# A change to a kernel

A Trainium2 kernel in raw Bass. Each change is traced through the code before it is run; then its result is given, and at the end why.

## The inputs

From the reference program:

~~~python
D_MODEL = 1024
BATCH = 1
SEQ = 256
DEPTH = 2
GRID_W = 64
CTX_LEN = 256
LN_EPS = 1e-5
D_CONV = 512
CONV_WIDTH = 31
N_Q_HEADS = 8
N_KV_HEADS = 2
HEAD_DIM = 64
WINDOW = 128
BLOCK = 128
ROPE_BASE = 10000.0
D_ATTN = N_Q_HEADS * HEAD_DIM
D_KV = N_KV_HEADS * HEAD_DIM
N_MLSTM_HEADS = 4
MLSTM_HEAD_DIM = 128
D_MLSTM = N_MLSTM_HEADS * MLSTM_HEAD_DIM
CHUNK = 64
N_GATE_COLS = 2 * 2 * N_MLSTM_HEADS
N_BRANCHES = 3
IN_SPLITS = (2 * D_CONV, D_ATTN, D_KV, D_KV, D_MLSTM, D_MLSTM, D_MLSTM, D_MLSTM, N_GATE_COLS, N_BRANCHES * D_MODEL)
D_IN = 2 * D_CONV + D_ATTN + 2 * D_KV + 4 * D_MLSTM + N_GATE_COLS + N_BRANCHES * D_MODEL
N_EXPERTS = 16
N_GROUPS = 4
EXPERTS_PER_GROUP = N_EXPERTS // N_GROUPS
TOP_K = 2
D_EXPERT = 512
kernel_name = "hybrid_conv_swa_mlstm_moe_dit"
_drawn_inputs = setup_inputs
def setup_inputs(seed: int = 0) -> dict:
    key = jax.random.key(seed)
    ks = iter(jax.random.split(key, 40))
    f32 = jnp.float32
    def nrm(shape, scale):
        return jax.random.normal(next(ks), shape, f32) * scale
    D = D_MODEL
    beta = (8.0 * DEPTH) ** -0.25
    f_bias = jnp.linspace(3.0, 6.0, N_MLSTM_HEADS, dtype=f32)
    ig_b = nrm((DEPTH, 2, N_MLSTM_HEADS), 0.1)
    fg_b = f_bias + nrm((DEPTH, 2, N_MLSTM_HEADS), 0.1)
    return {
        "x": nrm((BATCH, SEQ, D), 1.0),
        "c": nrm((BATCH, D), 1.0),
        "ctx": nrm((BATCH, CTX_LEN, D), 1.0),
        "c_ctx": nrm((D,), 1.0),
        "ln_in_g": 1.0 + nrm((D,), 0.02),
        "ln_in_b": nrm((D,), 0.02),
        "w_router": nrm((D, N_EXPERTS), D ** -0.5),
        "b_router": nrm((N_EXPERTS,), 0.01),
        "w_mod": nrm((DEPTH, D, 6 * D), D ** -0.5),
        "b_mod": nrm((DEPTH, 6 * D), 0.02),
        "w_in": nrm((DEPTH, D, D_IN), D ** -0.5),
        "conv_w": nrm((DEPTH, CONV_WIDTH, D_CONV), CONV_WIDTH ** -0.5),
        "conv_b": nrm((DEPTH, D_CONV), 0.02),
        "conv_ln_g": 1.0 + nrm((DEPTH, D_CONV), 0.02),
        "conv_ln_b": nrm((DEPTH, D_CONV), 0.02),
        "w_a_out": nrm((DEPTH, D_CONV, D), D_CONV ** -0.5),
        "attn_sink": nrm((DEPTH, N_Q_HEADS), 0.5),
        "w_b_out": nrm((DEPTH, D_ATTN, D), D_ATTN ** -0.5),
        "mlstm_gate_b": jnp.stack([ig_b, fg_b], axis=2),
        "mlstm_norm_g": 1.0 + nrm((DEPTH, D_MLSTM), 0.02),
        "w_c_out": nrm((DEPTH, D_MLSTM, D), D_MLSTM ** -0.5),
        "w_out": nrm((DEPTH, D, D), beta * D ** -0.5),
        "ln1_g": 1.0 + nrm((DEPTH, D), 0.02),
        "ln1_b": nrm((DEPTH, D), 0.02),
        "moe_w_gu": nrm((DEPTH, N_EXPERTS, D, 2 * D_EXPERT), D ** -0.5),
        "moe_w_dn": nrm((DEPTH, N_EXPERTS, D_EXPERT, D), beta * D_EXPERT ** -0.5),
        "ln2_g": 1.0 + nrm((DEPTH, D), 0.02),
        "ln2_b": nrm((DEPTH, D), 0.02),
    }
def setup_inputs(seed=0):
    import zlib
    import numpy as np
    out = dict(_drawn_inputs(seed))
    spreads = {}
    factors = {'conv_b': 6.042,
     'conv_ln_g': 7.382,
     'conv_ln_b': 8.0,
     'attn_sink': 22.82,
     'mlstm_norm_g': 7.351}
    for name, (base, spread) in spreads.items():
        noise = np.random.default_rng([zlib.crc32(name.encode()), seed]).standard_normal(out[name].shape)
        drawn = base * np.exp(spread * noise) if base else spread * noise
        out[name] = __import__('jax').numpy.asarray(drawn.astype(out[name].dtype))
    for name, factor in factors.items():
        out[name] = (out[name] * factor).astype(out[name].dtype)
    return out
~~~

## The kernel

This version passes the check below. Parts that the changes do not touch are left out, as marked.

~~~python
from contextlib import ExitStack
import numpy as np
import concourse.bass as bass
from concourse import mybir
F32 = mybir.dt.float32
ALU = mybir.AluOpType
ACT = mybir.ActivationFunctionType
AX_X = mybir.AxisListType.X
P = 128
D = 1024
KD = D // P
DEPTH = 2
S_LAT, S_CTX = 256, 256
T = S_LAT + S_CTX
TT = T // P
# ... lines 16 to 19 left out
NH, MH = 4, 128
WINDOW, GRID_W, ROPE_BASE = 128, 64, 10000.0
NE, NG, EPG, DE, TOP_K = 16, 4, 4, 512, 2
# ... lines 23 to 27 left out
NEG = -1e30
NS = 6
SLOT = KD * 256
# ... lines 31 to 44 left out
def token_tiles(layer):
    return TT if layer < DEPTH - 1 else S_LAT // P
def attention_groups(layer):
    return [(qt, g) for qt in range(token_tiles(layer)) for g in range(NKV)]
def attention_pairs(layer):
    return [(qt, g, p) for qt, g in attention_groups(layer) for p in range(2)]
def attention_steps(layer):
    return len(attention_pairs(layer)) + 3
def key_range(qt):
    return (0, T) if qt < S_LAT // P else (S_LAT, T)
# ... lines 55 to 76 left out
    return MOD_SPREAD.get(spot) if layer == 0 else None
def scan_ranges(s, d, n):
    lat, ctx = (0, 2 * P), None
    if s == 0:
        full = [(P, 2 * P)] if d == 0 else []
    elif s == 1:
        full = [] if d == 0 else [(0, P)]
    elif s == 2:
        full = [lat, (3 * P, 4 * P)] if d == 0 else [lat]
    else:
        full = [lat] if d == 0 else [lat, (2 * P, 3 * P)]
    return [r for r in full if r[1] <= n]
def scan_tiles(t, d):
    return [s for s in range(TT) if s == t or any(a <= t * P < b for a, b in scan_ranges(s, d, T))]
def joined(ranges):
    out = []
    for a, b in sorted(ranges):
        if out and out[-1][1] == a:
            out[-1] = (out[-1][0], b)
        else:
            out.append((a, b))
    return out
def blocks(layer):
    tokens = token_tiles(layer) * P
    return (TOP_K * tokens - NE) // CAP + NE
# ... lines 102 to 107 stand in the diff
    if which:
        return k % 2 == 1 or (tiles > 2 and h == 0)
    return h == 0
def fixed_bank(key):
    if key[0] == "S":
        return 2 * (key[2] % 2) + key[3]
    if key[0] == "PT":
        return 4 + key[3]
    if key[0] == "PV" or key == ("modt", 1):
        return 6
    if key[0] == "table":
        return 3
    if key == ("modt", 3):
        return 5
    if key[0] == "kq":
        return key[3]
    if key[0] == "bm" or key == ("modt", 2):
        return 4
    if key[0] == "hv":
        return 5 + key[3]
    if key[0] == "mo" and key[2] == 1:
        return 4 + key[3]
    return None
def psum_order():
    order = [("c",), ("prep",)]
    order += [("tr1", 0, 0, k) for k in range(KD // 2)]
    order += [("tr1", 0, 1, k) for k in range(2)] + [("modt", 0)]
    for l in range(DEPTH):
        nt = token_tiles(l)
        order += [("tr1", l, 0, k) for k in range(KD // 2) if l]
        order += [("tr1", l, 1, k) for k in range(2, KD // 2) if l == 0]
        for j in range(CT):
            order += [("val", l, j), ("gate", l, j)]
            order += [("tr1", l, 1, k) for k in range(KD // 2) if l and j == 0]
# ... lines 142 to 149 left out
        order += [("S", l, i, u) for i in range(2) for u in range(2)]
        order += [("mo", l, 1, h) for h in range(nt // 2)]
        n = len(attention_pairs(l))
        for i in range(attention_steps(l)):
            order += [("S", l, i, u) for u in range(2)] if 2 <= i < n else []
# ... lines 155 to 172 left out
        for h in range(nt // 2):
            order += [("tr2", l, h, k) for k in range(KD // 2)]
            order += [("nat", l, 0, c) for c in range(2)] if h else []
            order += [("router", l, h)]
        order += [("scores", l)]
        order += [("nat", l, t, c) for t in range(nt // 2 - 1, nt) for c in range(2)]
# ... lines 179 to 191 left out
def route_constants():
    p = np.arange(P)[:, None]
    blocks_from = np.broadcast_to(CAP * np.arange(MAX_BLOCKS + 1)[None, :], (P, MAX_BLOCKS + 1))
    places = np.broadcast_to(np.arange(S_LAT)[None, :], (P, S_LAT))
# ... lines 196 to 200 left out
def host_constants():
    nf = DH // 4
    inv = ROPE_BASE ** (-np.arange(nf, dtype=np.float32) / np.float32(nf))
    pos = np.arange(S_LAT)
# ... lines 205 to 212 left out
    q = np.arange(S_LAT).reshape(2, P, 1)
    k = np.arange(T).reshape(1, 1, T)
    band = np.where((np.abs(q - k) <= WINDOW) | (k >= S_LAT), 0.0, NEG).astype(np.float32).transpose(1, 0, 2)
# ... lines 216 to 221 left out
    return {
# ... lines 223 to 228 left out
        "k_rope": np.stack([cos, sin], 1).astype(np.float32),
        "k_band": np.ascontiguousarray(band),
        "k_tri": np.ascontiguousarray(tri),
    }
def build(nc, a, out):
    order, place = psum_order()
    with ExitStack() as ctx:
        def sb(name, shape):
            return ctx.enter_context(nc.sbuf_tensor(name, shape, F32))
        H = sb("H", [P, TT, D])
        uT = sb("uT", [P, KD, T])
        ring = sb("ring", [P, NS, SLOT])
        arena = sb("arena", [P, KD, T])
        upad = sb("upad", [P, CT, 2, S_LAT + 2 * PAD])
        convT = sb("convT", [P, CT, T])
        qkT = sb("qkT", [P, 6, T])
        v_tok = sb("v_tok", [P, TT, NKV * DH])
        mqk = sb("mqk", [P, 8, T])
        mv_tok = sb("mv_tok", [P, TT, NH, MH + 1])
        mo_tok = sb("mo_tok", [P, TT, NH, MH])
        yab = sb("yab", [P, 8, T])
        wgate = sb("wgate", [P, KD, 32])
        gate_select = sb("gate_select", [P, P])
        wrouter = sb("wrouter", [P, KD, 32])
# ... lines 253 to 259 stand in the diff
        smallT = sb("smallT", [P, DEPTH, N_MOD + 12])
        cT = sb("cT", [P, KD, MOD_AT + 32])
        select = sb("select", [P, 32])
        lnT = sb("lnT", [P, 2 * DEPTH, 2, KD])
        fold = sb("fold", [P, 2 * DEPTH, 2, KD, 2])
        cwT = sb("cwT", [P, DEPTH, CT, TAPS])
        modT = sb("modT", [P, DEPTH, N_MOD, 2])
        gate_bias = sb("gate_bias", [P, DEPTH])
        sink = sb("sink", [P, DEPTH, NQ])
        norm_g = sb("norm_g", [P, DEPTH, NH * MH])
        b_router = sb("b_router", [P, NE])
        negM_tok = sb("negM_tok", [64, T])
        gate_cols = sb("gate_cols", [P, 8, 64])
        eps = sb("eps", [P, 1])
        table_row = sb("table_row", [P, 1])
        ones_row = sb("ones_row", [64, T])
        ones_blk = sb("ones_blk", [P, NE])
        st = sb("st", [P, TT, 12])
        mv = sb("mv", [P, TT, 2])
        sd = sb("sd", [P, TT])
        rstd = sb("rstd", [P, TT])
        neg_sink = sb("neg_sink", [P, DEPTH, NQ])
        den = sb("den", [P, 3, 2])
        hstat = sb("hstat", [P, 4, TT * NH])
        per_head = hstat[:, :, :].rearrange("p a b -> p (a b)")
# ... lines 285 to 309 left out
        us = nc.dram_tensor("us", [T, D], F32).ap()
        ys = nc.dram_tensor("ys", [T * TOP_K * QUAD, D // QUAD], F32).ap()
# ... lines 312 to 322 left out
        y_tok = [buf.rearrange("p a b -> p (a b)")[:, u * 2 * D:(u + 1) * 2 * D] for buf in (arena[:, :, :], yab[:, :, :])
# ... lines 324 to 339 left out
        o += 2 * TT
        r_place = routing[:, o:o + 2 * TT].rearrange("p (c t) -> p c t", c=2)
        o += 2 * TT
        table = routing[:, o:o + 3 * MAX_BLOCKS]
        o += 3 * MAX_BLOCKS
        no_row = routing[:, o:o + MAX_BLOCKS]
        o += MAX_BLOCKS
        x_row_f, y_row_f = routing[:, o:o + MAX_BLOCKS], routing[:, o + MAX_BLOCKS:o + 2 * MAX_BLOCKS]
        assert o + 2 * MAX_BLOCKS <= 7 * T
        w_slot = table[:, 2 * MAX_BLOCKS:3 * MAX_BLOCKS]
        route_row = mqk[:, 7, 0:MAX_BLOCKS + 1 + S_LAT + 6 * TT + 1 + MAX_BLOCKS + QUAD * TT - 1]
        o = MAX_BLOCKS + 1
        block_from, latent_row = route_row[:, 0:o], route_row[:, o:o + S_LAT]
        place_row, place_in_block = latent_row[:, 0:P], latent_row[:, 0:CAP]
        o += S_LAT
        r_told = route_row[:, o:o + 6 * TT].rearrange("p (c t s) -> p c t s", c=2, s=3)
        o += 6 * TT
        quarter_row, block_ids, block_ends = route_row[:, o:o + 1], route_row[:, o + 1:o + 1 + MAX_BLOCKS], route_row[:, o + 1 + MAX_BLOCKS:]
        x_blk = convT[:, :, :].rearrange("p a b -> p (a b)").rearrange("p (u d) -> p u d", u=2)
        xT_blk = mo_tok[:, :, :, :].rearrange("p a b c -> p (a b c)").rearrange("p (u k t) -> p u k t", u=2, k=KD)
        y_blk = qkT[:, 0, :].rearrange("p (u c) -> p u c", u=2)
        to_token = qkT[:, 1, :].rearrange("p (u t) -> p u t", u=2)
        g2_last = upad[:, :, :, :].rearrange("p a b c -> p (a b c)")[:, D:2 * D]
        silu_blk = qkT[:, 2, 0:2 * P].rearrange("p (u c) -> p u c", u=2)
        gated_blk = qkT[:, 2, 2 * P:4 * P].rearrange("p (u c) -> p u c", u=2)
# ... lines 365 to 370 stand in the diff
            return (ln_g, ln_b) if w % 2 == 0 else g_rows
        g_rows = [qkT[:, 4:6, :].rearrange("p a b -> p (a b)"),
                  upad[:, :, :, :].rearrange("p a b c -> p (a b c)")[:, 0:D]]
        tri_buf = upad[:, :, :, :].rearrange("p a b c -> p (a b c)")[:, 0:2 * TT * P]\
            .rearrange("p (u s t) -> p u s t", u=2, s=TT)
        r_cover = convT[0:1, 0:2, :].rearrange("p a b -> p (a b)")[:, 0:MAX_BLOCKS * NE].rearrange("p (b e) -> p b e", e=NE)
        mod_rows = upad[:, :, :, :].rearrange("p a b c -> p (a b c)")[:, 2 * TT * P:2 * TT * P + 512]
        upad_flat = upad[:, :, :, :].rearrange("p a b c -> p (a b c)")
        probs_buf = [[upad_flat[:, 0:T], upad_flat[:, T:2 * T]], [arena[:, 4, :], arena[:, 7, :]]]
        rden_buf = upad_flat[:, 3 * T:3 * T + 2 * P]
        pT_buf = [convT[:, :, :], arena[:, 0:4, :]]
        router_rows = upad[:, :, :, :].rearrange("p a b c -> p (a b c)")[:, 2 * TT * P:2 * TT * P + T]
        hacc = convT[:, :, :].rearrange("p t (h d) -> p t h d", h=NH)
        hsq = arena[:, 0:TT, :].rearrange("p t (h d) -> p t h d", h=NH)
        yc = qkT
        sig = mqk
        psum = [ctx.enter_context(nc.psum_tensor(f"psum{b}", [P, 512], F32)) for b in range(BANKS)]
        def sem(name):
            return ctx.enter_context(nc.semaphore(name))
        ready = [sem(f"psum_ready{b}") for b in range(ROTATED)]
        drained = [sem(f"psum_drained{b}") for b in range(ROTATED)]
        mod_used, mod_kept = sem("modulation_half_used"), sem("modulation_rows_kept")
        loaded = [sem(f"slot_loaded{s}") for s in range(NS)]
        c_rows_loaded, rows_loaded = sem("c_rows_loaded"), sem("small_rows_loaded")
        setup_loaded = sem("setup_loaded")
# ... lines 396 to 398 left out
        ln_loaded = sem("ln_rows_loaded")
        wgate_loaded = sem("wgate_loaded")
        wgate_cleared = sem("wgate_cleared")
        consts_set = sem("consts_set")
        c_ready = sem("c_ready")
        h_ready = sem("h_ready")
        ln_var, ln_std = sem("ln_var"), sem("ln_std")
        conv_ready, sq_ready, scaled_ready, ya_ready = (sem("conv_ready"), sem("conv_squares"), sem("conv_scaled"),
                                                        sem("ya_ready"))
        rope_ready = sem("rope_ready")
        yb_done = sem("attention_done")
        gate_x, gate_l, gate_m, gate_em = sem("gate_negabs"), sem("gate_softplus"), sem("gate_m"), sem("gate_exp_m")
        rden_kept = sem("reciprocal_rows_kept")
        s_ready, p_exp, rden_ready = sem("scores_max_ready"), sem("probs_exp"), sem("reciprocals_ready")
        tri_ready, forward_ready = sem("tri_ready"), sem("forward_weights_ready")
        hc_ready, hsq_ready, hvar, hstd, hn_ready = (sem("head_centered"), sem("head_squares"), sem("head_var"),
                                                     sem("head_std"), sem("head_normed"))
        merged_ready = sem("merged_ready")
        out_gates_ready = sem("output_gates_ready")
        G_BANK, D_BANK, H_BANK, X_BANK = (0, 1), (2, 3), (4, 5), (6, 7)
        quads_ready = [sem(f"quad_transposes_ready{i}") for i in range(2)]
        quads_drained = [sem(f"quad_transposes_drained{i}") for i in range(2)]
        up_drained = sem("block_up_drained")
        silu_ready = sem("block_silu_ready")
        hidT_ready, hidT_drained = sem("block_hidden_transposed"), sem("block_hidden_drained")
# ... lines 424 to 429 stand in the diff
        us_stored = [sem(f"token_rows_stored{t}") for t in range(TT)]
        route_row_loaded, routed = sem("routing_constants_loaded"), sem("slot_rows_ready")
        y_stored = [sem(f"block_output_stored{u}") for u in range(2)]
        picked, counted, told_ready = sem("choices_ready"), sem("slots_ready"), sem("slots_told")
        first_told = sem("first_quad_told")
        to_token_ready, block_added = sem("block_to_token_ready"), sem("block_added_to_tokens")
        gathered = [sem(f"outputs_gathered{t}") for t in range(TT)]
        dve_chain, act_chain, out_sent = sem("dve_chain"), sem("act_chain"), sem("out_sent")
        def bank(*key):
            return psum[place[key][0]]
        def wait_ready(eng, *key):
            eng.wait_ge(ready[place[key][0]], place[key][1] + 1)
        def wait_bank(pe, *key):
            if place[key][1] > 0:
                pe.wait_ge(drained[place[key][0]], place[key][1])
        def wait_drained(eng, *key):
            eng.wait_ge(drained[place[key][0]], place[key][1] + 1)
        def ready_of(*key):
            return ready[place[key][0]]
        def drained_of(*key):
            return drained[place[key][0]]
        blk_base = [sum(n_blocks[:l]) for l in range(DEPTH)]
        quad_base = [sum(n_quads[:l]) for l in range(DEPTH)]
        def up_bank(l, b):
            return psum[G_BANK[b % 2]][:, 0:2 * P]
# ... lines 455 to 471 left out
        def slot8(s):
            return ring[:, s, :].rearrange("p (k n) -> p k n", k=KD)
        def slot4(s):
            return ring[:, s, :].rearrange("p (k n) -> p k n", k=FT)
        def slot_wide(s):
            return ring[:, s, :].rearrange("p (k n) -> p k n", k=4)
        stream = []
        for l in range(DEPTH):
            nt = token_tiles(l)
# ... lines 481 to 520 left out
            for x in range(NS):
                stream.append((("expert", l, x), w_used[2 * x + 1], blk_base[l] + n_blocks[l]))
        index = {key: n for n, (key, _, _) in enumerate(stream)}
        def slot_of(*key):
            return index[key] % NS
        def wait_slot(eng, *key):
            n = index[key]
            layers_before = sum(index[("expert", l, 0)] < n for l in range(DEPTH))
            eng.wait_ge(loaded[n % NS], 32 * (n // NS + 1 - layers_before))
        block = ctx.enter_context(nc.Block())
        setup, small, first_small = [], [], []
        def row_pairs():
# ... lines 533 to 548 left out
            setup.append((rope[:, :, :], a["k_rope"]))
            setup.append((before[:, :], a["k_before"]))
            setup.append((band[:, :, :], a["k_band"]))
# ... lines 552 to 565 left out
        def _(sp):
            def load(key):
                s = index[key] % NS
# ... lines 569 to 576 left out
                elif kind == "a":
# ... lines 578 to 580 left out
                elif kind in ("v", "kk"):
                    c0 = C_V if kind == "v" else C_K
                    pairs = [(w8[:, 4 * g:4 * g + 4, 0:P], win[l][:, 4 * g:4 * g + 4, c0:c0 + P]) for g in range(2)]
                elif kind in ("q", "mqk", "mv", "mo"):
                    c0 = {"q": C_Q, "mqk": C_MQ, "mv": C_MV, "mo": C_MO}[kind] + 256 * key[2]
                    pairs = [(w8[:, 4 * g:4 * g + 4, :], win[l][:, 4 * g:4 * g + 4, c0:c0 + 256]) for g in range(2)]
                elif kind in ("bga", "bgb", "bgc"):
                    c0 = C_BG + "abc".index(kind[2]) * D + 256 * key[2]
                    pairs = [(w8[:, 4 * g:4 * g + 4, :], win[l][:, 4 * g:4 * g + 4, c0:c0 + 256]) for g in range(2)]
                elif kind == "yab":
                    c = slice(256 * key[2], 256 * key[2] + 256)
                    pairs = [(w8[:, 4 * g:4 * g + 4, :], wbr[l][g][:, :, c]) for g in range(2)]
                elif kind == "yc":
                    c = slice(256 * key[2], 256 * key[2] + 256)
                    pairs = [(w8[:, 2 * g:2 * g + 2, :], wbr[l][2][:, 2 * g:2 * g + 2, c]) for g in range(2)]
                elif kind == "out":
                    c = slice(256 * key[2], 256 * key[2] + 256)
                    pairs = [(w8[:, 4 * g:4 * g + 4, :], wout[l][:, 4 * g:4 * g + 4, c]) for g in range(2)]
                for dst, src in pairs:
                    sp.dma_start(dst, src).then_inc(loaded[s], 16)
            def load_when_free(key):
                n = index[key]
                if key == ("a", 1, 0):
                    for t in range(2):
                        sp.wait_ge(gathered[t], 16)
                if n >= NS:
                    sp.wait_ge(stream[n - NS][1], stream[n - NS][2])
                load(key)
            def expert_parts(l):
                gu = a["moe_w_gu"][l].rearrange("e (p k) n -> k e p n", k=KD)
                dn = a["moe_w_dn"][l].rearrange("e (x p) n -> x e p n", x=FT)
                return [gu[x] for x in range(KD)] + [dn[x] for x in range(FT)]
            def stage_first_parts(l):
                wait_ready(sp, "yb", l, KD - 1)
# ... lines 615 to 620 stand in the diff
                    n = index[("expert", l, x // 2)]
                    if x % 2 == 0:
                        sp.wait_ge(stream[n - NS][1], stream[n - NS][2])
                    sp.dma_start(ring[:, n % NS, (x % 2) * D:(x % 2 + 1) * D], parts[x][0]).then_inc(w_loaded[x], 16)
# ... lines 625 to 631 stand in the diff
                        elif x == 8:
                            sp.wait_ge(quads_ready[1], quad_base[l] + 1)
                            for t in range(nt):
                                sp.wait_ge(us_stored[t], 16 * (l + 1))
                        sp.dma_start(staging[x], parts[x][e]).then_inc(w_staged[x], 16)
            for dst, src in first_small:
                sp.dma_start(dst, src).then_inc(c_rows_loaded, 16)
            keys = [key for key, _, _ in stream]
            at = 0
            while at < len(keys):
                key = keys[at]
                l = key[1]
                if key[0] == "expert":
                    load_expert(l)
                    at += NS
                else:
                    load_when_free(key)
                    at += 1
                    if key == ("out", l, 3):
                        stage_first_parts(l)
            for t in range(2):
                sp.wait_ge(h_ready, sum(NORM_TILES) - 1 + t)
                sp.dma_start(out[0, t * P:(t + 1) * P, :], H[:, t, :]).then_inc(out_sent, 16)
            sp.wait_ge(out_sent, 32)
            for u in range(2):
                sp.wait_ge(quad_loaded[u], 16 * quads_before(DEPTH, u))
            for x in range(NX):
                sp.wait_ge(w_loaded[x], 16 * NE * DEPTH)
        @block.gpsimd
        def _(pool):
# ... lines 662 to 666 left out
            def dispatch_and_collect(l):
                nt, nb, nquad = token_tiles(l), n_blocks[l], n_quads[l]
# ... lines 669 to 671 left out
                for t in range(nt):
                    for h in range(2):
                        wait_drained(pool, "nat", l, t, h)
# ... lines 675 to 702 left out
                for b in range(nb):
                    if l:
# ... lines 705 to 708 left out
                        continue
# ... lines 710 to 721 left out
            for tile, (name, n) in enumerate((("x", S_LAT // P), ("ctx", S_CTX // P))):
                pool.dma_start(H[:, 2 * tile:2 * tile + 2, :],
# ... lines 724 to 730 left out
            for l in range(DEPTH):
# ... lines 732 to 736 left out
                pool.wait_ge(hn_ready, l + 1)
                pool.dma_start(route_row, a["k_route"]).then_inc(route_row_loaded, 16)
                wait_drained(pool, "out", l, 3, token_tiles(l) // 2 - 1)
# ... lines 740 to 747 left out
        pairs_done = [0, len(attention_pairs(0))]
        groups_done = [0, len(attention_groups(0))]
        @block.tensor
        def _(pe):
# ... lines 752 to 771 left out
            for l in range(DEPTH):
                nt = token_tiles(l)
# ... lines 774 to 796 left out
                def transposes(which, h, first=0, last_k=KD // 2):
                    pe.wait_ge(h_ready, 2 * (norm_halves(2 * l + which) + h + 1))
                    for k in range(first, last_k):
                        key = ("tr2" if which else "tr1", l, h, k)
                        wait_bank(pe, *key)
                        for i in range(4):
                            t, c = 2 * h + i % 2, 2 * k + i // 2
                            last = nc.tensor.transpose(bank(*key)[:, i * P:(i + 1) * P], H[:, t, c * P:(c + 1) * P],
# ... lines 805 to 820 left out
                def inputs_ready(h):
                    for k in range(KD // 2):
                        wait_drained(pe, "tr1", l, h, k)
                def by_channel(w, cols, width, *key):
                    wait_bank(pe, *key)
                    for k in range(KD):
                        if key == ("val", l, 0) and k % 2 == 0:
                            for h in range(width // 256):
                                wait_drained(pe, "tr1", l, h, k // 2)
# ... lines 830 to 864 left out
                for t in range(5):
                    wait_drained(pe, "qk", l, t)
                    wait_bank(pe, "perm", l, t)
                    done(mm(bank("perm", l, t)[:, 0:S_LAT], perm[:, :], qkT[:, t, 0:S_LAT]), "perm", l, t)
# ... lines 869 to 873 left out
                def by_token(kind, c, tiles):
                    wait_slot(pe, kind, l, c)
                    w = slot8(slot_of(kind, l, c))
                    for h in range(tiles // 2):
# ... lines 878 to 885 left out
                        elif c == 0:
# ... lines 887 to 899 left out
                pairs, groups = attention_pairs(l), attention_groups(l)
                pe.wait_ge(rope_ready, 6 * (l + 1))
                def scores(i):
                    qt, g, p = pairs[i]
                    k0, k1 = key_range(qt)
                    for u in range(2):
                        wait_bank(pe, "S", l, i, u)
                    for u in range(2):
                        r = slice(DH * u, DH * u + DH)
                        done(mm(bank("S", l, i, u)[:, k0:k1], qkT[r, 2 * g + p, qt * P:(qt + 1) * P],
                                qkT[r, 4 + g, k0:k1]), "S", l, i, u)
# ... lines 911 to 971 left out
                def weighted_values(i):
# ... lines 973 to 977 left out
                    for half in range(nt // 2):
                        wait_bank(pe, "hv", l, i, half)
                        for t in (2 * half, 2 * half + 1):
                            tiles = scan_tiles(t, d)
                            for s in tiles:
                                o = (t % 2) * (MH + 1)
                                last = mm(bank("hv", l, i, half)[:, o:o + MH + 1],
                                          w_buf[:, 4 * (i % 2) + s, t * P:(t + 1) * P],
                                          mv_tok[:, s, h, :], s == tiles[0], s == tiles[-1])
# ... lines 987 to 1007 left out
                pe.wait_ge(hn_ready, l + 1)
# ... lines 1009 to 1056 left out
                def natural(t):
                    for c in range(2):
                        wait_bank(pe, "nat", l, t, c)
                        for k in range(4):
                            last = nc.tensor.transpose(bank("nat", l, t, c)[:, k * P:(k + 1) * P],
                                                       uT[:, 4 * c + k, t * P:(t + 1) * P], ident[:, :])
                        done(last, "nat", l, t, c)
# ... lines 1064 to 1105 left out
                def first_quad():
                    pe.wait_ge(first_told, l + 1)
                    for t in range(nt):
                        for c in range(2):
                            wait_drained(pe, "nat", l, t, c)
# ... lines 1111 to 1149 left out
                def part(x):
                    return ring[:, index[("expert", l, x // 2)] % NS, (x % 2) * D:(x % 2 + 1) * D]
                def up(b, pieces, loads):
                    for k in pieces:
                        pe.wait_ge(w_loaded[k], loads)
# ... lines 1155 to 1160 left out
                def hidden_transposes(b):
# ... lines 1162 to 1166 left out
                    elif b >= 2:
# ... lines 1168 to 1170 left out
                def down(b, loads):
# ... lines 1172 to 1174 left out
                    elif b >= 2:
                        pe.wait_ge(down_drained, b - 1)
                    for x in range(FT):
                        pe.wait_ge(w_loaded[KD + x], loads)
# ... lines 1179 to 1229 left out
        def _(act):
# ... lines 1231 to 1245 left out
            for l in range(DEPTH):
                nt = token_tiles(l)
# ... lines 1248 to 1256 left out
                def modulate(which, h, k):
                    key = ("tr2" if which else "tr1", l, h, k)
# ... lines 1259 to 1287 left out
                def natural(t):
                    for c in range(2):
                        wait_ready(act, "nat", l, t, c)
                        f(u_nat[:, t, :].rearrange("p (k r) -> p r k", k=KD)[:, c * 64:(c + 1) * 64, :],
                          bank("nat", l, t, c)[:, :].rearrange("p (r k) -> p r k", k=KD), ACT.Copy)\
                            .then_inc(drained_of("nat", l, t, c), 1)
# ... lines 1294 to 1308 left out
                for t in range(5):
                    wait_ready(act, "perm", l, t)
                    f(arena[:, t // 2, (t % 2) * S_LAT:(t % 2 + 1) * S_LAT], bank("perm", l, t)[:, 0:S_LAT], ACT.Copy)\
# ... lines 1312 to 1317 left out
                def values(c):
                    for h in range(TT // 2):
                        wait_ready(act, "mv", l, c, h)
                        key = ("mv", l, c, h)
                        f(mv_tok[:, 2 * h:2 * h + 2, 2 * c:2 * c + 2, 0:MH],
# ... lines 1323 to 1331 left out
                values(0)
# ... lines 1333 to 1335 left out
                values(1)
# ... lines 1337 to 1348 left out
                pairs = attention_pairs(l)
                def probs(i):
# ... lines 1351 to 1353 left out
                    for u in range(2):
                        f(probs_buf[i % 2][u][:, k0:k1], bank("S", l, i, u)[:, k0:k1], ACT.Exp, scale=A_SCALE,
                          bias=a_neg[:, i % 4, u:u + 1], accum_out=a_sum[:, (i // 2) % 2, 2 * p + u:2 * p + u + 1])\
                            .then_inc(drained_of("S", l, i, u), 1)
# ... lines 1358 to 1488 left out
        def _(dve):
# ... lines 1490 to 1500 left out
            v.memset(mv_tok[:, :, :, MH:MH + 1], 1.0)
            v.memset(ones_blk[:, :], 1.0)
            link(v.memset(ones_row[:, :], 1.0))
            link(v.memset(cT[:, :, :], 0.0))
            wait_ready(dve, "c")
            v.tensor_copy(cT[:, :, MOD_AT:MOD_AT + 2], bank("c")[:, 0:16].rearrange("p (c k) -> p k c", c=2))\
                .then_inc(drained_of("c"), 1)
            def statistics(t):
                v.bn_stats(st[:, t, 0:6], H[:, t, 0:512])
                link(v.bn_stats(st[:, t, 6:12], H[:, t, 512:1024]))
                return v.bn_aggr(mv[:, t, :], st[:, t, :])
            def norm_half(w, h):
                pair = (2 * h, 2 * h + 1)
                for t in pair:
                    last = statistics(t)
                last.then_inc(ln_var, 1)
                dve.wait_ge(ln_std, norm_halves(w) + h + 1)
                link(v.reciprocal(rstd[:, 2 * h:2 * h + 2], sd[:, 2 * h:2 * h + 2]))
                for t in pair:
                    v.tensor_scalar(H[:, t, :], H[:, t, :], mv[:, t, 0:1], rstd[:, t:t + 1], ALU.subtract, ALU.mult)\
                        .then_inc(h_ready, 1)
            def gain_and_bias(w, t):
                l, which = divmod(w, 2)
                g_row, b_row = ln_rows_of(w)
                dve.wait_ge(ln_loaded, 32 * (w + 1))
                wait_ready(dve, "tr2" if which else "tr1", l, t // 2, KD // 2 - 1)
# ... lines 1527 to 1533 stand in the diff
                    dve.wait_ge(rows_used, w + 1)
            def fold_norm(w):
                l, which = divmod(w, 2)
                sh, sc = (SH1, SC1) if which == 0 else (SH2, SC2)
                scale, shift = modT[:, l, sc:sc + KD, :], modT[:, l, sh:sh + KD, :]
                g, b = (lnT[:, w, i, :].unsqueeze(2).broadcast_to([P, KD, 2]) for i in range(2))
                v.tensor_tensor(fold[:, w, 0, :, :], scale, g, ALU.mult)
                link(v.tensor_tensor(fold[:, w, 1, :, :], scale, b, ALU.mult))
                v.tensor_tensor(fold[:, w, 1, :, :], fold[:, w, 1, :, :], shift, ALU.add).then_inc(folded, 1)
            for h in range(TT // 2):
                dve.wait_ge(x_loaded[h], 16)
                norm_half(0, h)
            wait_ready(dve, "prep")
            prep = bank("prep")
            v.tensor_copy(lnT[:, :, :, :], prep[:, 384:384 + 32 * DEPTH].rearrange("p (w i k) -> p w i k", w=2 * DEPTH, i=2))
            v.tensor_copy(smallT[:, :, :], prep[:, 0:120].rearrange("p (l c) -> p l c", l=DEPTH))
            v.tensor_copy(cwT[:, :, :, :], prep[:, 136:136 + 8 * TAPS].rearrange("p (l j w) -> p l j w", l=DEPTH, j=CT))\
                .then_inc(drained_of("prep"), 1)
            wait_drained(dve, "prep")
            for sc in (SC1, SC2):
                last = v.tensor_scalar(smallT[:, :, sc:sc + KD], smallT[:, :, sc:sc + KD], 1.0, None, ALU.add)
            link(last)
            for l in range(DEPTH):
                nt = token_tiles(l)
                n = nt * P
# ... lines 1559 to 1573 left out
                    wait_drained(dve, "modt", 0)
                    fold_norm(0)
                def modulate(which):
                    dve.wait_ge(folded, 2 * l + which + 1)
                    tiles = nt if which else TT
                    for h in range(tiles // 2):
                        for k in range(KD // 2):
                            if on_scalar(which, h, k, tiles):
                                continue
                            key = ("tr2" if which else "tr1", l, h, k)
                            wait_ready(dve, *key)
                            for c in range(2):
                                x = 2 * k + c
                                last = v.tensor_scalar(uT[:, x, h * 256:(h + 1) * 256], bank(*key)[:, c * 256:(c + 1) * 256],
                                                       fold[:, 2 * l + which, 0, x, h:h + 1],
                                                       fold[:, 2 * l + which, 1, x, h:h + 1], ALU.mult, ALU.add)
                            last.then_inc(drained_of(*key), 1)
                modulate(0)
                v.memset(upad[:, :, :, 0:PAD], 0.0)
                link(v.memset(upad[:, :, :, PAD + S_LAT:], 0.0))
                for j in range(CT):
                    wait_ready(dve, "val", l, j)
                    wait_drained(dve, "gate", l, j)
                    v.tensor_tensor(upad[:, j, 0:streams, PAD:PAD + S_LAT],
                                    bank("val", l, j)[:, 0:n].rearrange("p (s t) -> p s t", s=streams),
# ... lines 1599 to 1605 stand in the diff
                    .then_inc(drained_of("igs", l), 1)
                wait_drained(dve, "igs", l)
                cv = convT[:, :, :].rearrange("p j (s t) -> p j s t", s=2)
                for w in range(TAPS):
                    for j in range(CT):
                        src = upad[:, j, 0:streams, w:w + S_LAT]
                        if w == 0:
                            last = v.tensor_scalar(cv[:, j, 0:streams], src, cwT[:, l, j, 0:1],
                                                   smallT[:, l, N_MOD + j:N_MOD + j + 1], ALU.mult, ALU.add)
                        else:
                            last = v.scalar_tensor_tensor(cv[:, j, 0:streams], src, cwT[:, l, j, w:w + 1],
                                                          cv[:, j, 0:streams], ALU.mult, ALU.add)
                    if w < TAPS - 1:
                        link(last)
                last.then_inc(conv_ready, 1)
                for t in range(5):
                    wait_drained(dve, "perm", l, t)
                    partner = arena[:, t // 2, (t % 2) * S_LAT:(t % 2 + 1) * S_LAT]
                    v.tensor_tensor(partner, partner, rope[:, 1, :], ALU.mult)
                    link(v.tensor_tensor(qkT[:, t, 0:S_LAT], qkT[:, t, 0:S_LAT], rope[:, 0, :], ALU.mult))
                    v.tensor_tensor(qkT[:, t, 0:S_LAT], qkT[:, t, 0:S_LAT], partner, ALU.add).then_inc(rope_ready, 1)
                dve.wait_ge(rope_ready, 6 * l + 5)
                v.tensor_copy(qkT[64:128, 5, :], qkT[64:128, 4, :])
                link(v.tensor_copy(qkT[0:64, 5, :], qkT[64:128, 4, :]))
                v.tensor_copy(qkT[64:128, 4, :], qkT[0:64, 4, :]).then_inc(rope_ready, 1)
# ... lines 1631 to 1636 left out
                def reorder(dst, src, back):
                    lat, ctx_ = (slice(0, S_LAT), slice(S_LAT, T))
                    rev_lat, rev_ctx = slice(S_LAT - 1, None, -1), slice(T - 1, S_LAT - 1, -1)
# ... lines 1640 to 1667 left out
                pairs, groups = attention_pairs(l), attention_groups(l)
# ... lines 1669 to 1671 left out
                def maxima(i):
# ... lines 1673 to 1675 left out
                    for u in range(2):
                        wait_ready(dve, "S", l, i, u)
                        s = bank("S", l, i, u)
                        if k0 == 0:
                            far = slice((1 - qt) * P, (2 - qt) * P)
                            link(v.tensor_tensor(s[:, far], s[:, far], band[:, qt, far], ALU.add))
# ... lines 1682 to 1753 left out
                for i in range(len(UNITS) + 1):
# ... lines 1755 to 1757 left out
                    elif i % 2 == 0:
# ... lines 1759 to 1790 left out
                v.tensor_tensor(hv, hv, mo_tok[:, 0:nt], ALU.mult).then_inc(hn_ready, 1)
# ... lines 1792 to 1805 left out
                for h in range(nt // 2):
                    for c in range(4):
# ... lines 1808 to 1813 left out
                        hh = H[:, 2 * h:2 * h + 2, c * 256:(c + 1) * 256]
# ... lines 1815 to 1912 left out
                for c in range(2):
                    v.scalar_tensor_tensor(in_place[:, c, 0:nt, :],
                                           r_place[:, c, 0:nt].unsqueeze(2).broadcast_to([P, nt, CAP]), float(CAP),
                                           place_in_block.unsqueeze(1).broadcast_to([P, nt, CAP]), ALU.add, ALU.is_equal)
                    last = v.tensor_tensor(told[:, c, 0:nt, :, :],
                                           in_block[:, c, 0:nt, :].unsqueeze(2).broadcast_to([P, nt, 3, MAX_BLOCKS]),
                                           r_told[:, c, 0:nt, :].unsqueeze(3).broadcast_to([P, nt, 3, MAX_BLOCKS]), ALU.mult)
                last.then_inc(told_ready, 1)
                dve.wait_ge(quads_ready[1], quad_base[l] + 1)
                v.tensor_copy(xT_blk[:, 0, 4:8, :], psum[X_BANK[1]][:, :].rearrange("p (k t) -> p k t", k=4))\
                    .then_inc(quads_drained[1], 1)
                wait_ready(dve, "table", l)
                v.tensor_copy(table, bank("table", l)[:, 0:3 * MAX_BLOCKS]).then_inc(drained_of("table", l), 1)
                wait_drained(dve, "table", l)
                link(v.tensor_scalar(no_row, table[:, 0:MAX_BLOCKS], 0.5, NO_ROW, ALU.is_lt, ALU.mult))
                link(v.scalar_tensor_tensor(x_row_f, table[:, 0:MAX_BLOCKS], -1.0, no_row, ALU.add, ALU.add))
                for i in range(QUAD):
                    last = v.tensor_copy(x_row[i * CAP:(i + 1) * CAP, :], x_row_f[i * CAP:(i + 1) * CAP, i:MAX_BLOCKS:QUAD])
                last.then_inc(routed, 1)
                if l == 0:
                    link(v.tensor_scalar(no_row, no_row, quarter_row, None, ALU.add))
                    link(v.scalar_tensor_tensor(y_row_f, table[:, MAX_BLOCKS:2 * MAX_BLOCKS], float(QUAD), no_row, ALU.mult, ALU.add))
                    v.tensor_copy(y_row[:, :], y_row_f).then_inc(routed, 1)
                    modulation(3)
                dve.wait_ge(counted, l + 1)
# ... lines 1938 to 1947 stand in the diff
                    y = y_tok[t][:, 0:D]
                    if l:
                        dve.wait_ge(block_added, QUAD * n_blocks[l])
                        for half in range(2):
                            wait_drained(dve, "g2", l, half)
                        for q in range(QUAD):
                            cols = slice(q * 2 * P, (q + 1) * 2 * P)
                            last = v.tensor_tensor(y[:, cols], token_bank(t, q), g2_last[:, cols], ALU.mult)
                        link(last)
                        link(v.tensor_tensor(H[:, t, :], H[:, t, :], y, ALU.add))
                        return
                    dve.wait_ge(gathered[t], 16 * (l + 1))
                    link(v.tensor_tensor(y, y, y_tok[t][:, D:2 * D], ALU.add))
                    for c in range(2):
                        wait_drained(dve, "g2", l, 2 * (t // 2) + c)
                    link(v.tensor_tensor(y, y, g_rows[t // 2], ALU.mult))
                    link(v.tensor_tensor(H[:, t, :], H[:, t, :], y, ALU.add))
                if l < DEPTH - 1:
                    for h in range(nt // 2):
                        for t in (2 * h, 2 * h + 1):
                            add_experts(t)
                        norm_half(2 * l + 2, h)
            for t in range(2):
                add_experts(t)
                statistics(t).then_inc(ln_var, 1)
            dve.wait_ge(ln_loaded, 32 * (2 * DEPTH + 1))
            for t in range(2):
                dve.wait_ge(ln_var, norm_halves(2 * DEPTH) + t + 1)
                link(v.scalar_tensor_tensor(H[:, t, :], H[:, t, :], mv[:, t, 0:1], ln_g, ALU.subtract, ALU.mult))
                dve.wait_ge(ln_std, norm_halves(2 * DEPTH) + t + 1)
                link(v.reciprocal(rstd[:, t:t + 1], sd[:, t:t + 1]))
                v.scalar_tensor_tensor(H[:, t, :], H[:, t, :], rstd[:, t:t + 1], ln_b, ALU.mult, ALU.add).then_inc(h_ready, 1)
# ... lines 1980 to 1982 left out
def kernel(**inputs):
# ... lines 1984 to 1992 left out
    out = nc.dram_tensor("out", (1, S_LAT, D), F32, kind="ExternalOutput").ap()
# ... lines 1994 to 1996 left out
~~~

## The check

Each version is built for the chip and then run in the instruction-level simulator with its race detector on. The run must end, and the outputs must be finite and agree with the reference within bounds. A version can fail by a data race, a semaphore race, a deadlock, NaN or inf, wrong values, a read of memory that it has not written, or a refusal by the build. The simulator fills memory that was never written with NaN and refuses most reads of bytes that still belong to an earlier tile.

## Change 1, to the kernel above

~~~diff
--- before.py
+++ after.py
@@ -102,6 +102,8 @@
 def block_quads(layer):
     return (blocks(layer) + QUAD - 1) // QUAD
 NORM_TILES = [TT] + [token_tiles(l) for l in range(DEPTH) for which in range(2)]
+def carried_tiles(w):
+    return min(NORM_TILES[w], token_tiles(w // 2))
 def norm_halves(w):
     return sum(NORM_TILES[:w]) // 2
 def on_scalar(which, h, k, tiles):
@@ -253,7 +255,8 @@
         ident = sb("ident", [P, P])
         perm = sb("perm", [P, P])
         before = sb("before", [P, P])
-        rope = sb("rope", [P, 2, S_LAT])
+        rope_row = sb("rope_row", [P, D])
+        rope = rope_row[:, 0:2 * S_LAT].rearrange("p (a s) -> p a s", a=2)
         band = sb("band", [P, 2, T])
         tri = sb("tri", [P, 2, P])
         ones_mean = sb("ones_mean", [P, P])
@@ -365,6 +368,11 @@
         hid_blk = qkT[:, 3, 0:2 * P].rearrange("p (u c) -> p u c", u=2)
         hT_blk = v_tok[:, 0:2, :]
         staging = [buf[:, 2 * x:2 * x + 2, :].rearrange("p a b -> p (a b)") for buf in (yab, uT, arena) for x in range(4)]
+        values = mv_tok[:, :, :, :].rearrange("p a b c -> p (a b c)")
+        staging_even = [values[:, 0:D], values[:, D:2 * D], H[:, 2, :], H[:, 3, :],
+                        band[:, :, :].rearrange("p a b -> p (a b)"), rope_row[:, :]]
+        def two_deep(l, x):
+            return l == DEPTH - 1 and x < len(staging_even)
         ln_rows = mo_tok[:, :, :, :].rearrange("p a b c -> p (a b c)")
         ln_g, ln_b = ln_rows[:, 0:D], ln_rows[:, D:2 * D]
         def ln_rows_of(w):
@@ -424,6 +432,7 @@
         down_drained = sem("block_down_drained")
         w_loaded = [sem(f"expert_part_loaded{x}") for x in range(NX)]
         w_staged = [sem(f"expert_part_staged{x}") for x in range(NX)]
+        w_staged_even = [sem(f"even_expert_part_staged{x}") for x in range(6)]
         w_used = [sem(f"expert_part_used{x}") for x in range(NX)]
         up_ready, down_ready = w_used[KD - 1], w_used[NX - 1]
         quad_loaded = [sem(f"quad_tokens_loaded{u}") for u in range(2)]
@@ -615,6 +624,12 @@
                 parts = expert_parts(l)
                 for x in range(4):
                     sp.dma_start(staging[x], parts[x][1]).then_inc(w_staged[x], 16)
+                if l:
+                    sp.wait_ge(hn_ready, l + 1)
+                    wait_ready(sp, "tr1", l, 1, KD // 2 - 1)
+                    wait_ready(sp, "S", l, len(attention_pairs(l)) - 1, 1)
+                    for x in range(len(staging_even)):
+                        sp.dma_start(staging_even[x], parts[x][2]).then_inc(w_staged_even[x], 16)
             def load_expert(l):
                 parts = expert_parts(l)
                 for x in range(NX):
@@ -625,7 +640,14 @@
                 nt = token_tiles(l)
                 for e in range(1, NE):
                     for x in range(4 if e == 1 else 0, NX):
-                        if e > 1:
+                        if two_deep(l, x):
+                            if e == 2:
+                                continue
+                            sp.wait_ge(w_loaded[x], 16 * (NE * l + e - 1))
+                            if e % 2 == 0:
+                                sp.dma_start(staging_even[x], parts[x][e]).then_inc(w_staged_even[x], 16)
+                                continue
+                        elif e > 1:
                             sp.wait_ge(w_loaded[x], 16 * (NE * l + e))
                         elif x == 4:
                             wait_ready(sp, "nat", l, nt - 1, 1)
@@ -1527,7 +1549,7 @@
                 dve.wait_ge(h_ready, 2 * (norm_halves(w) + t // 2 + 1))
                 link(v.scalar_tensor_tensor(H[:, t, :], H[:, t, :], ALPHA, g_row, ALU.mult, ALU.mult))
                 ins = v.scalar_tensor_tensor(H[:, t, :], b_row, ALPHA, H[:, t, :], ALU.mult, ALU.add)
-                if t < NORM_TILES[w] - 1:
+                if t < carried_tiles(w) - 1:
                     link(ins)
                 else:
                     ins.then_inc(rows_used, 1)
@@ -1599,7 +1621,7 @@
                                     arena[:, 4 + j % 2, 0:n].rearrange("p (s t) -> p s t", s=streams), ALU.mult)\
                         .then_inc(drained_of("val", l, j), 1)
                     wait_drained(dve, "val", l, j)
-                for t in range(TT):
+                for t in range(carried_tiles(2 * l)):
                     gain_and_bias(2 * l, t)
                 wait_ready(dve, "igs", l)
                 v.tensor_scalar(grow[:, 7, :], bank("igs", l)[:, :], gate_bias[:, l:l + 1], None, ALU.add)\
@@ -1938,10 +1960,17 @@
                 for e in range(1, NE):
                     before_e = dve.value_load(blocks_to[0:1, e - 1:e], min_val=1, max_val=n_blocks[l])
                     for x in range(NX):
-                        dve.wait_ge(w_staged[x], 16 * ((NE - 1) * l + e))
+                        source = staging[x]
+                        if two_deep(l, x) and e % 2 == 0:
+                            source = staging_even[x]
+                            dve.wait_ge(w_staged_even[x], 16 * (e // 2))
+                        elif two_deep(l, x):
+                            dve.wait_ge(w_staged[x], 16 * ((NE - 1) * l + (e + 1) // 2))
+                        else:
+                            dve.wait_ge(w_staged[x], 16 * ((NE - 1) * l + e))
                         dve.wait_ge(w_used[x], before_e + blk_base[l])
                         n = index[("expert", l, x // 2)]
-                        v.tensor_copy(ring[:, n % NS, (x % 2) * D:(x % 2 + 1) * D], staging[x]).then_inc(w_loaded[x], 16)
+                        v.tensor_copy(ring[:, n % NS, (x % 2) * D:(x % 2 + 1) * D], source).then_inc(w_loaded[x], 16)
                     if 0 <= e - FIRST_GAIN < nt:
                         gain_and_bias(2 * l + 1, e - FIRST_GAIN)
                 def add_experts(t):
~~~

### Trace

1. Hunks in order.
 - `carried_tiles(w)`: min of NORM_TILES and token_tiles.
 - `rope` becomes a view of the new `rope_row` [P, 1024], 2048 bytes per partition larger.
 - `values`, `staging_even` (six buffers: two in `mv_tok`, `H[:,2]`, `H[:,3]`, `band`, `rope_row`) and `two_deep`.
 - `w_staged_even[0..5]`: six new semaphores.
 - `stage_first_parts`: on layer 1, three waits and six DMAs of expert 2.
 - `load_expert`: a new first branch in the if/elif chain of waits.
 - `gain_and_bias`: the `rows_used` tile changes; its caller loops over fewer tiles.
 - DVE copy loop: source and wait depend on the parity of e.

2. Tile counts. NORM_TILES = [4,4,4,2,2]. `carried_tiles` gives w=0: min(4,4)=4, w=1: 4, w=2: min(4,2)=2, w=3: 2. In layer 1, `gain_and_bias(2, t)` runs for t=0,1, and t=1 meets `t < 1` as false, so it does `ins.then_inc(rows_used, 1)` and the count reaches 3 for `wait_ge(rows_used, w + 1)`. Layer 0 still ends at t=3. Counts agree. H tiles 2 and 3 lose their scaling in layer 1, but the output, `add_experts` and the residual loops there use only `range(nt // 2)` with nt=2, so nothing printed reads them.

3. Is `rope` still a legal operand? `rope_row[:, 0:512]` viewed as (2, 256) gives the same shape as before; `rope[:, 1, :]` is [P,256], and the setup DMA writes `rope[:, :, :]` under that view. The tail 512 columns are written by the staging DMA before any read. The name `values` is also defined inside the ScalarE function, where `def values(c)` is local and shadows it only there; `staging_even` was built beforehand. The space total needs lines 285 to 309, which are left out.

4. Are the even buffers free when expert 2 is first staged? The `mv_tok` readers are the "hv" matmuls; `hn_ready` is incremented by the final `v.tensor_tensor(hv, hv, mo_tok...)`, after the products were taken, and SP waits for 2. The view uses 2048 of 4*4*129 = 2064 elements, in bounds. `band` and `rope` are read by VectorE earlier in its program than the `hn_ready` increment; their read instructions sit in linked chains. H tiles 2 and 3 are read by the layer 1 "tr1" h=1 transposes; SP waits for k=3 of that half, and the Trainium skill's TensorE page states that matmuls complete in program order, so k=0..2 are done. The write of these tiles reached `h_ready`, on which TensorE waited.

5. Can the new waits block SP for ever? `stage_first_parts(1)` runs after ("out",1,3) was issued; TensorE takes `pe.wait_ge(hn_ready, l + 1)` before its later phase, and the weights behind `hn_ready` come earlier in the stream, as do those of "tr1" and "S". ("S",1,7,1) exists in the order, since there are 8 pairs. No cycle shows.

6. Parity counts, layer 1, x<6. After copy e, `w_loaded[x]` is 16*(16+e+1). SP at e=3 waits for 16*18, meaning copy 1 is done, and `staging[x]` is free. At e=4 it waits for 16*19: copy 2 is done, and the even buffer is free. At e=15 it waits for 16*30: copy 13 is done. VectorE waits for `w_staged` at 16*(15+1), 16*(15+2) for e=1, 3, and 16*(15+8) for e=15; odd stagings number 8, matching. Even waits are 16*1 for e=2 up to 16*7 for e=14; one early staging plus e=4..14 gives 7. These counts close.

7. Which waits did the chain lose at e=1? Before, x=4 with e=1 fell to `elif x == 4: wait_ready(sp, "nat", l, nt - 1, 1)`. Now `if two_deep(l, x)` is tested first, and for l=1, x=4 it is true (4 < 6). Its body does `sp.wait_ge(w_loaded[4], 16 * (16 + 1 - 1))`, that is 256. Layer 0 brings that semaphore to 16*16 = 256 with its own last copy, so the wait is already met. e is odd, so control goes to `sp.dma_start(staging[x], parts[x][e])`. The "nat" wait is not executed in layer 1 at all.

8. What does `staging[4]` hold? The list goes over yab, uT, arena with four pieces each, so x=4 is `uT[:, 0:2, :]`; x=5, 6, 7 cover the rest of uT. x=6 and x=7 at e=1 match neither `e > 1` nor x == 4 nor x == 8, so they go with no wait. All of uT is overwritten by four DMAs. Its readers include `natural(t)`: `nc.tensor.transpose(..., uT[:, 4 * c + k, t * P:(t + 1) * P], ...)`, and its writers include `modulate(1)` through `uT[:, x, h * 256:(h + 1) * 256]`.

9. Does another wait on SP order these? Before the e loop, `load_expert` waits only on `stream[n - NS][1]`, the use of the six stream keys before the experts. The key after which staging starts is ("out",1,3). Using those weights ends at the out projection, which comes before the norm, "tr2", the modulate writes and "nat". The stream's lines 481 to 520 are left out, but the printed tail of `load_expert` holds no hidden line. The waits in step 4 are all of earlier phases too. The first later guard is at x == 8: `quads_ready[1]` and `us_stored`, which comes after x=4..7 have been issued. The DMA of expert 1 parts can therefore land while uT is being written by modulate or read by TensorE for the transposes. Nothing printed orders the two sides.

10. Remaining places. Layer 0 keeps its chain, since `two_deep` is false there. x=8 in layer 1 is not two_deep, so its arena guard stays. The closing wait `w_loaded` >= 16*NE*DEPTH is still reached by all parts.

11. Weighing. The parity scheme, the tile trimming and the even buffers hold. The lost "nat" wait exposes uT in layer 1 on every schedule: SP gets there by the out projection, long before the natural transposes finish. Overwritten uT would also give wrong values, but the race detector should report the unordered DMA write first. The forecast is a data race on uT.

Verdict before the run: it fails with a data race (chance of passing: 4 in 100).

### Result

The version failed with a data race.

~~~text
RaceCondition: Single-core race (core 0)
WRITE(uT) without proper synchronization with prior op WRITE(uT) that updates expert_part_staged4 to 256, but this WRITE only waited on expert_part_staged4 >= 240. The prior op is SDMA packets on HWDGE queue of SP (qSPDynamicHW) engines 0,1,2,3,4,5,6,7,8,9,10,11,12,13,14,15 (#474 on engine 0).
Prior Instruction I-842 :  SP DMACopy wait:S[expert_part_loaded4]>=256 out=[dt.float32@uT_set:[[4096, 128], [1, 1024]]] in=[dt.float32@in_moe_w_gu_set+17829888:[[8192, 128], [1, 1024]]] queue=qSPDynamicHW mode=Copy oob_is_err=True cce_op=AluOpType.bypass single_packet=False ant_dge_precooked=True  update:S[expert_part_staged4]+=16
Current Instruction I-16435 : DVE TensorScalarPtr wait:S[psum_ready2]>=55 out=[dt.float32@uT_set:[[4096, 128], [1, 256]]] in=[dt.float32@psum2_set:[[512, 128], [1, 256]], dt.float32@fold_set+96:[[128, 128], [1, 1]], dt.float32@fold_set+112:[[128, 128], [1, 1]]] op0=AluOpType.mult reverse0=False op1=AluOpType.add reverse1=False apply_transpose=False is_tensor_scalar_addr=False is_scalar_tensor_tensor=False is_tensor_tensor_scan=False negate_second_output=False 
~~~

## Trying a fix

Step 7 found it. I-842 is the layer 1, e=1 fill of `staging[4]`, with only `expert_part_loaded4` >= 256 before it; I-16435 is a `modulate(1)` write of `uT`. At e=1 the branch order must again reach the "nat" wait, which also covers x=5 to 7.

~~~diff
--- before.py
+++ after.py
@@ -641,5 +641,5 @@
                 for e in range(1, NE):
                     for x in range(4 if e == 1 else 0, NX):
-                        if two_deep(l, x):
+                        if two_deep(l, x) and e > 1:
                             if e == 2:
                                 continue
~~~

At e=1, x=4 now takes the "nat" wait before any DMA overwrites `uT`, and x=5 follows it on SP. From e=3 the parity counts are unchanged, and the dropped 256 wait protected nothing else. No cycle is added, because the kernel before the change already takes this wait in both layers. The remaining risk is a second fault hidden by the first: an alias of `mv_tok`, `band` or `H` in lines left out. Chance of passing: 85 in 100.

The patched version passed the check.

The run confirms that the restored "nat" wait closes the race; the patched version was not run on a chip. The patch cures the fault: SP again waits for the natural transposes before it refills `uT` in layer 1, as before the change. The even buffers and the parity scheme stay whole. What it gives up is only the wait for 256, already met. The printed lines show no other place to mend.

## Why change 1 failed

Overlapping accesses from different engines, at least one of them a write, need an order; the Trainium skill's overview calls unsynchronised access to the same memory a real hazard. Before the change, the branch `elif x == 4` supplied it in both layers, and SP's program order carried it to the later pieces of `uT`. A chip is exposed too: weights could overwrite activations, or modulate could overwrite staged weights.

The trace in hindsight. The forecast before the first run was right. Step 7 decided it by finding the "nat" wait unreachable at l=1, x=4; steps 8 and 9 named `uT` and the modulate writes.

Step 2 has one false phrase: the output and `add_experts` "use only `range(nt // 2)`". Both final loops take `range(2)`, tiles 0 and 1, so tiles 2 and 3 stay unread there and its conclusion holds.

The parity counts of step 6 recount correctly: 8 odd and 7 even stagings. Step 3 left the space total open because lines are left out; the build reached the simulator, which settles it. Step 9 rested partly on the left-out stream lines for the keys before the experts. The patched version passed with the early staging into the even buffers in place, so no second fault lay behind the first under this check.

To carry over. When a new case is put at the head of an if/elif chain of waits, list for each index which old branch it now hides, and check that the replacing wait, or another one, still orders the accesses that the hidden wait ordered. A wait already met by an earlier layer's counts shows no work of the present layer complete.
